# A change to a kernel

A Trainium2 kernel in raw Bass. Each change is traced through the code before it is run; then its result is given, and at the end why.

## The inputs

From the reference program:

~~~python
D_MODEL = 1024
BATCH = 1
SEQ = 512
DEPTH = 1
CONV_WIDTH = 512
CONV_KERNEL = 31
N_HEADS = 8
QK_NOPE_DIM = 64
QK_ROPE_DIM = 32
V_HEAD_DIM = 64
Q_LORA_RANK = 384
KV_LORA_RANK = 256
ROPE_THETA = 10000.0
Q_BLOCK = 128
QK_HEAD_DIM = QK_NOPE_DIM + QK_ROPE_DIM
MLA_WIDTH = N_HEADS * V_HEAD_DIM
D_FF = 2816
FFN_KERNEL = 3
N_BRANCHES = 2
NORM_EPS = 1e-6
IN_SPLITS = (2 * CONV_WIDTH, Q_LORA_RANK, KV_LORA_RANK, QK_ROPE_DIM, N_BRANCHES * D_MODEL)
D_IN = 2 * CONV_WIDTH + Q_LORA_RANK + KV_LORA_RANK + QK_ROPE_DIM + N_BRANCHES * D_MODEL
ATT_HEADS = 8
ATT_HEAD_DIM = 128
KV_LATENT = 256
IDX_HEADS = 8
IDX_DIM = 64
TOPK_MAX = 256
ATT_SCALE = ATT_HEAD_DIM ** -0.5
INDEX_SCALE = (IDX_HEADS ** -0.5) * (IDX_DIM ** -0.5)
DN_HEADS = 8
DN_DK = 128
DN_DV = 128
CONV_WIDTH_2 = 4
CHUNK = 64
N_GROUPS = 4
EXPERTS_PER_GROUP = 8
N_EXPERTS = N_GROUPS * EXPERTS_PER_GROUP
EXPERT_TOPK = 2
EXPERT_FF = 512
MOE_BLOCK = 128
LN_EPS = 1e-5
RMS_EPS = 1e-6
N_IN = sum(COL_SIZES)
def setup_inputs(seed=0):
    out = dict(first_inputs(seed))
    for name, value in second_inputs(seed + 1).items():
        if name != "x":
            out[name + "_2"] = value
    return out
def setup_inputs(seed=0):
    import zlib
    import numpy as np
    out = dict(_drawn_inputs(seed))
    spreads = {}
    factors = {'norm1_g': 4.662,
     'conv_dw_b': 3.056,
     'conv_ln_g': 4.217,
     'conv_ln_b': 4.872,
     'b_conv_out': 3.364,
     'q_norm_g': 8.0,
     'kv_norm_g': 8.0,
     'norm2_g': 3.224,
     'ffn_dw_b': 3.06,
     'b_ada_2': 3.941,
     'kv_norm_g_2': 8.0,
     'dn_norm_g_2': 26.552}
    for name, (base, spread) in spreads.items():
        noise = np.random.default_rng([zlib.crc32(name.encode()), seed]).standard_normal(out[name].shape)
        drawn = base * np.exp(spread * noise) if base else spread * noise
        out[name] = jnp.asarray(drawn.astype(out[name].dtype))
    for name, factor in factors.items():
        out[name] = (out[name] * factor).astype(out[name].dtype)
    return out
~~~

## The kernel

This version passes the check below. Parts that the changes do not touch are left out, as marked.

~~~python
from contextlib import ExitStack
import numpy as np
import concourse.bass as bass
from concourse import mybir
ACT = mybir.ActivationFunctionType
ALU = mybir.AluOpType
AX = mybir.AxisListType
F32 = mybir.dt.float32
I32 = mybir.dt.int32
U32 = mybir.dt.uint32
P = 128
S = 512
# ... lines 13 to 15 left out
CW, CK = 512, 31
CT = CW // P
HPAD = CK // 2
# ... lines 19 to 21 left out
FT = FF // P
# ... lines 23 to 37 left out
        at = len(self.blocks)
# ... lines 39 to 43 left out
    def job(self, name, i, engine, blocks=None, shared=None):
# ... lines 45 to 69 left out
def plan_first(p):
# ... lines 71 to 73 left out
    for t in range(CT):
        p.job("cgate", t, "act", column_blocks("w_in", D, span(CW + t * P)))
        p.job("cval", t, "dve", column_blocks("w_in", D, span(t * P)))
# ... lines 77 to 143 left out
        for j, at in enumerate((C_WI, C_A, C_B)):
# ... lines 145 to 153 left out
    both = np.concatenate([gate[:, :, :half], up[:, :, :half], gate[:, :, half:], up[:, :, half:]], axis=2)
# ... lines 155 to 167 left out
VECS = {}
def vec_layout():
    at = 0
    for name, n in (("norm1_g", 8), ("conv_dw_w", CT * CK), ("conv_dw_b", CT), ("conv_ln_g", CT),
                    ("conv_ln_b", CT), ("b_conv_out", 8), ("q_norm_g", 3), ("kv_norm_g", 2),
# ... lines 173 to 176 left out
        VECS[name] = (at, n)
# ... lines 178 to 180 left out
def vec_array(inputs):
    out = np.zeros((P, NVEC), np.float32)
    def put(name, a):
        at, n = VECS[name]
# ... lines 185 to 187 left out
    for name, n in (("norm1_g", 8), ("conv_dw_b", CT), ("conv_ln_g", CT), ("conv_ln_b", CT),
# ... lines 189 to 192 left out
    put("conv_dw_w", inputs["conv_dw_w"][0].reshape(CK, CT, P).transpose(2, 1, 0).reshape(P, -1))
# ... lines 194 to 205 left out
class Core:
    def __init__(self, nc, ctx, plan, args):
# ... lines 208 to 214 left out
        self.vecs = self.sb("vecs", [P, NVEC])
# ... lines 216 to 230 left out
    def sem(self, name):
        if name not in self.sems:
            self.sems[name] = self.ctx.enter_context(self.nc.semaphore(name))
        return self.sems[name]
    def vec(self, name, i=0):
        at = VECS[name][0] + i
        return self.vecs[:, at:at + 1]
    def view(self, at, *shape):
        n = int(np.prod(shape))
        assert at + n <= ARENA, (at, n)
        v = self.arena[:, at:at + n]
        if len(shape) == 2:
            return v.rearrange("p (a b) -> p a b", a=shape[0])
        if len(shape) == 3:
            return v.rearrange("p (a b c) -> p a b c", a=shape[0], b=shape[1])
        return v
# ... lines 247 to 254 left out
    def put_away(self, name, i):
        who, value = self.plan.emptied[name, i]
        return self.sem("emptied_" + who), value
# ... lines 258 to 260 left out
    def weight(self, at, n=1):
# ... lines 262 to 268 left out
X_, H_, BIG_ = 0, 4096, 8192
U_ = BIG_ + FT * S
CV_ = U_ + CT * (S + CK - 1)
C_ = CV_ + CT * S
# ... lines 273 to 276 left out
O_ = TMP_ + 6 * S
# ... lines 278 to 283 left out
def first_pe(c, pe):
    x, h = c.view(X_, DT, S), c.view(H_, DT, S)
    qn, kvn = c.view(C_, 3, S), c.view(C_ + 3 * S, 2, S)
    qT, kT, v = c.view(BIG_, H1, S), c.view(BIG_ + 4096, H1, S), c.view(BIG_ + 8192, TT, S)
# ... lines 288 to 290 left out
    cv, mg, act = c.view(CV_, CT, S), c.view(BIG_, DT, S), c.view(BIG_, FT, S)
# ... lines 292 to 295 left out
            pe.wait_ge(*c.bank_free(name, i))
        bank, at = c.bank(name, i), c.plan.first[name, i]
        for k in range(tiles):
            if k == 0 or (at + k) % CHUNK == 0:
                pe.wait_ge(*c.landed(at + k))
            if ready:
                pe.wait_ge(c.sem(ready), k + 1)
            m = pe.matmul(bank, c.weight(at + k), rhs(k), start=k == 0, stop=k == tiles - 1)
        m.then_inc(c.sem("job_done"), 1)
    def column_sum(name, k, tiles):
        if k == 0 and c.reused(name, 0):
            pe.wait_ge(*c.bank_free(name, 0))
        squares[0] += 1
        pe.wait_ge(c.sem("squares"), squares[0])
        m = pe.matmul(c.bank(name, 0), c.ones[:, :], sq[:, k % 4, :], start=k == 0, stop=k == tiles - 1)
        m.then_inc(c.sem("job_done") if k == tiles - 1 else sq_used, 1)
    def column_sums(name, tiles):
        for k in range(tiles):
            column_sum(name, k, tiles)
    pe.wait_ge(c.sem("constants"), 2)
    column_sums("ss1", DT)
    pe.wait_ge(c.sem("h1"), DT)
    for t in range(CT):
        gemm("cgate", t, lambda k: h[:, k, :], DT)
        gemm("cval", t, lambda k: h[:, k, :], DT)
    for t in range(3):
        gemm("qc", t, lambda k: h[:, k, :], DT)
    for t in range(2):
        gemm("kvc", t, lambda k: h[:, k, :], DT)
    column_sums("ssq", 3)
    gemm("kr", 0, lambda k: h[:, k, :], DT)
    column_sums("sskv", 2)
    for i in range(H1):
        gemm("uq", i, lambda k: qn[:, k, :], 3, ready=None if i else "qn")
    pe.wait_ge(c.sem("kvn"), 2)
    for i in range(H1 // 2):
        gemm("uk", i, lambda k: kvn[:, k, :], 2)
    for t in range(TT):
        pe.wait_ge(*c.bank_free("v", t))
        bank = c.bank("v", t)
        pe.wait_ge(*c.landed(c.plan.first["v", t]))
        for k in range(2):
            m = pe.matmul(bank, kvn[:, k, t * P:(t + 1) * P],
                          c.weight(c.plan.first["v", t] + 4 * k, 4), start=k == 0, stop=k == 1)
        m.then_inc(c.sem("job_done"), 1)
    n = H1 * TT
    pe.wait_ge(c.sem("kr_spread"), H1)
    pe.wait_ge(*c.put_away("v", TT - 1))
    for i in range(n + 2):
        if i < n:
            hd, t = i // TT, i % TT
            pe.wait_ge(*c.bank_free("sc", i))
            bank = c.bank("sc", i)
            pe.wait_ge(*c.put_away("uq", hd))
            pe.wait_ge(*c.put_away("uk", hd // 2))
            pe.matmul(bank, qT[0:96, hd, t * P:(t + 1) * P], kT[0:96, hd, :], start=True, stop=True) \
                .then_inc(c.sem("job_done"), 1)
        if 1 <= i <= n:
            pe.wait_ge(*c.bank_free("pt", i - 1))
            bank = c.bank("pt", i - 1)
            pe.wait_ge(*c.put_away("sc", i - 1))
            for k in range(TT):
                m = pe.transpose(bank[:, k * P:(k + 1) * P], prob[:, (i - 1) % 2, k * P:(k + 1) * P], c.ident[:, :])
            m.then_inc(c.sem("job_done"), 1)
        if i >= 2:
            j = i - 2
            hd = j // TT
            pe.wait_ge(*c.bank_free("pv", j))
            bank = c.bank("pv", j)
            pe.wait_ge(*c.put_away("pt", j))
            for k in range(TT):
                m = pe.matmul(bank[:, 0:VD], probT[:, j % 2, k, :], v[:, k, hd * VD:(hd + 1) * VD],
                              start=k == 0, stop=k == TT - 1)
            m.then_inc(c.sem("job_done"), 1)
    for t in range(TT):
        pe.wait_ge(*c.bank_free("ot", t))
        bank = c.bank("ot", t)
        pe.wait_ge(*c.put_away("pv", n - TT + t))
        for j in range(TT):
            m = pe.transpose(bank[:, j * P:(j + 1) * P], o[:, t, j * P:(j + 1) * P], c.ident[:, :])
# ... lines 376 to 382 stand in the diff
    for t in range(DT):
        gemm("g1", t, lambda k: h[:, k, :], DT)
        if t == 0:
            column_sums("cvar", CT)
        gemm("g2", t, lambda k: h[:, k, :], DT)
        gemm("co", t, lambda k: cv[:, k, :], CT, ready=None if t else "cn")
        pe.wait_ge(*c.put_away("ot", TT - 1))
        gemm("mo", t, lambda k: oT[:, k, :], TT)
    pe.wait_ge(*c.put_away("mo", DT - 1))
    for t in range(DT):
        gemm("wo", t, lambda k: mg[:, k, :], DT)
        if t >= 2:
            column_sum("ss2", t - 2, DT)
    for k in (DT - 2, DT - 1):
        column_sum("ss2", k, DT)
    for t in range(FT):
        gemm("fg", t, lambda k: h[:, k, :], DT, ready=None if t else "h2")
        gemm("fu", t, lambda k: h[:, k, :], DT)
    pe.wait_ge(c.sem("act"), FT)
    for t in range(DT):
        gemm("fd", t, lambda k: act[:, k, :], FT)
        if t >= 2:
            column_sum("ssf", t - 2, DT)
    for k in (DT - 2, DT - 1):
        column_sum("ssf", k, DT)
def first_act(c, a):
    x, h = c.view(X_, DT, S), c.view(H_, DT, S)
    qc, kvc, kr = c.view(C_, 3, S), c.view(C_ + 3 * S, 2, S), c.view(C_ + 5 * S, S)
    qT, kT, v = c.view(BIG_, H1, S), c.view(BIG_ + 4096, H1, S), c.view(BIG_ + 8192, TT, S)
    sq, tmp, rstd = c.view(SQ_, 4, S), c.view(TMP_, 6, S), c.view(RS_, S)
    prob, probT = c.view(TMP_, 2, S), c.view(TMP_ + 2 * S, 2, S)
    o, oT, cv = c.view(O_, TT, S), c.view(C_, TT, S), c.view(CV_, CT, S)
    nmax, rsum = c.view(SM_, 4), c.view(SM_ + 4, 4)
    eps = c.cons[:, 0:1]
    used = [0]
    def squares(source, tiles, before=lambda k: None, tables=False):
        for k in range(tiles):
            if tables and k == tiles - 1:
                a.activation(nmax[:, 3:4], eps, ACT.Sqrt)
            before(k)
            if k >= 4:
                used[0] += 1
                a.wait_ge(c.sem("squares_used"), used[0])
            a.activation(sq[:, k % 4, :], source(k), ACT.Square).then_inc(c.sem("squares"), 1)
        used[0] += tiles - 1 - max(tiles - 4, 0)
    def root(name, width, out=None):
        a.wait_ge(*c.finished(name, 0))
        bank = c.bank(name, 0)
        a.activation(rstd if out is None else out, bank, ACT.Sqrt, bias=eps, scale=1.0 / width) \
            .then_inc(c.emptied("act", name, 0), 1)
    a.wait_ge(c.sem("vectors"), 16)
    a.wait_ge(c.sem("constants"), 2)
    for k in range(2):
        a.wait_ge(c.sem(f"x{k}"), 16)
    squares(lambda k: x[:, k, :], DT)
    a.wait_ge(c.sem("angle"), 1)
    a.activation(c.view(TAB_, S)[64:P], c.view(TAB_, S)[64:P], ACT.Sin).then_inc(c.sem("table"), 1)
    root("ss1", D)
    for t in range(CT):
        a.wait_ge(*c.finished("cgate", t))
        bank = c.bank("cgate", t)
        if t >= 2:
            a.wait_ge(*c.put_away("cval", t - 2))
        a.activation(tmp[:, t % 2, :], bank, ACT.Sigmoid).then_inc(c.emptied("act", "cgate", t), 1)
    for t in range(3):
        a.wait_ge(*c.finished("qc", t))
        bank = c.bank("qc", t)
        a.activation(sq[:, t, :], bank, ACT.Square).then_inc(c.sem("squares"), 1)
        a.activation(qc[:, t, :], bank, ACT.Copy).then_inc(c.emptied("act", "qc", t), 1)
    used[0] += 2
    a.wait_ge(c.sem("h1"), DT)
    for t in range(2):
        a.wait_ge(*c.finished("kvc", t))
        bank = c.bank("kvc", t)
        a.activation(kvc[:, t, :], bank, ACT.Copy).then_inc(c.emptied("act", "kvc", t), 1)
    root("ssq", QR)
    a.drain()
    for t in range(2):
        a.activation(sq[:, t, :], kvc[:, t, :], ACT.Square).then_inc(c.sem("squares"), 1)
    used[0] += 1
# ... lines 463 to 505 left out
    squares(lambda k: cv[:, k, :], CT, lambda k: a.wait_ge(c.sem("centred"), k + 1))
# ... lines 507 to 510 left out
    for k in range(CT):
        a.wait_ge(c.sem("scaled"), k + 1)
        a.activation(cv[:, k, :], cv[:, k, :], ACT.Silu, bias=c.vec("conv_ln_b", k), scale=c.vec("conv_ln_g", k)) \
            .then_inc(c.sem("cn"), 1)
    for t in range(DT):
        if t:
            a.wait_ge(*c.finished("g1", t))
            bank = c.bank("g1", t)
            if t >= 2:
                a.wait_ge(*c.put_away("co", t - 2))
            a.activation(tmp[:, t % 2, :], bank, ACT.Sigmoid).then_inc(c.emptied("act", "g1", t), 1)
        a.wait_ge(*c.finished("g2", t))
        bank = c.bank("g2", t)
        if t >= 2:
            a.wait_ge(*c.put_away("mo", t - 2))
        a.activation(tmp[:, 2 + t % 2, :], bank, ACT.Sigmoid).then_inc(c.emptied("act", "g2", t), 1)
    modulation_act(c, a)
    squares(lambda k: x[:, k, :], DT, lambda k: a.wait_ge(*c.put_away("wo", k)), True)
    a.wait_ge(c.sem("scaled"), CT)
    root("ss2", D)
    for t in range(FT):
        for j, name in enumerate(("fg", "fu")):
            f = t + j * FT
            a.wait_ge(*c.finished(name, t))
            bank = c.bank(name, t)
            if t >= 2:
                a.wait_ge(c.sem("act"), t - 1)
            w = VECS["ffn_dw_w"][0] + 3 * f
            a.activation(tmp[:, 2 * (t % 2) + j, :], bank, ACT.Identity, bias=c.vec("ffn_dw_b", f),
                         scale=c.vecs[:, w + 1:w + 2]).then_inc(c.sem("middle_tap"), 1)
        a.wait_ge(*c.put_away("fg", t))
        a.activation(tmp[:, 2 * (t % 2), :], tmp[:, 2 * (t % 2), :], ACT.Silu).then_inc(c.sem("gate_silu"), 1)
    squares(lambda k: x[:, k, :], DT, lambda k: a.wait_ge(*c.put_away("fd", k)), True)
    a.wait_ge(c.sem("h2"), DT)
    root("ssf", D)
def first_dve(c, v):
    x, h = c.view(X_, DT, S), c.view(H_, DT, S)
    qc, kvc, kr = c.view(C_, 3, S), c.view(C_ + 3 * S, 2, S), c.view(C_ + 5 * S, S)
    qT = c.view(BIG_, H1, S)
    u, cv = c.view(U_, CT, S + CK - 1), c.view(CV_, CT, S)
    tmp, rstd, tab = c.view(TMP_, 6, S), c.view(RS_, S), c.view(TAB_, S)
    rstd_kv = c.view(TMP_ + 2 * S, S)
    probT, o = c.view(TMP_ + 2 * S, 2, S), c.view(O_, TT, S)
    mg, act = c.view(BIG_, DT, S), c.view(BIG_, FT, S)
    nmax, rsum, rinv = c.view(SM_, 4), c.view(SM_ + 4, 4), c.view(SM_ + 8, 4)
    def rows_times_root(out, source, gain, tiles, name, root):
        for k in range(tiles):
            v.scalar_tensor_tensor(out[:, k, :], source[:, k, :], c.vec(gain, k), root, ALU.mult, ALU.mult) \
                .then_inc(c.sem(name), 1)
    v.wait_ge(c.sem("vectors"), 16)
    v.wait_ge(c.sem("positions"), 16)
    ang, turns = tmp[64:P, 0, :], tmp[64:P, 1, :]
    v.tensor_copy(turns, c.view(TMP_ + 2 * S, S)[64:P].bitcast(I32))
    v.drain()
    v.tensor_scalar(ang, turns, c.vec("freq")[64:P], None, ALU.mult)
    v.drain()
    v.tensor_scalar(turns, ang, 1.0 / TWO_PI, c.vec("turn")[64:P], ALU.mult, ALU.add)
    v.drain()
    v.tensor_scalar(turns, turns, 12582912.0, None, ALU.add)
    v.drain()
    v.tensor_scalar(turns, turns, -12582912.0, None, ALU.add)
    v.drain()
    for part in (6.28125, 0.0019340515136718750, 1.2556138e-6):
        v.scalar_tensor_tensor(ang, turns, -part, ang, ALU.mult, ALU.add)
        v.drain()
    v.tensor_scalar(ang, ang, c.vec("phase")[64:P], float(np.float32(3.1415925)), ALU.add, ALU.min)
    v.drain()
    v.tensor_scalar(tab[64:P], ang, -float(np.float32(3.1415925)), None, ALU.max).then_inc(c.sem("angle"), 1)
    v.wait_ge(c.sem("x0"), 16)
    v.wait_ge(c.sem("x1"), 16)
    v.wait_ge(*c.put_away("ss1", 0))
    v.reciprocal(rstd, rstd)
    v.drain()
    rows_times_root(h, x, "norm1_g", DT, "h1", rstd)
    v.wait_ge(c.sem("pads"), 1)
    for t in range(CT):
        v.wait_ge(*c.finished("cval", t))
        bank = c.bank("cval", t)
        v.wait_ge(*c.put_away("cgate", t))
        v.tensor_tensor(u[:, t, HPAD:HPAD + S], bank, tmp[:, t % 2, :], ALU.mult) \
            .then_inc(c.emptied("dve", "cval", t), 1)
# ... lines 592 to 598 stand in the diff
                    v.tensor_scalar(cv[:, t, :], u[:, t, 0:S], w, c.vec("conv_dw_b", t), ALU.mult, ALU.add)
                else:
                    m = v.scalar_tensor_tensor(cv[:, t, :], u[:, t, j:j + S], w, cv[:, t, :], ALU.mult, ALU.add)
                    if j == CK - 1:
                        m.then_inc(c.sem("conv"), 1)
            v.drain()
            yield
    taps = conv_taps()
    def rotate(bank, out, scale):
        v.scalar_tensor_tensor(out[64:96], bank[64:96], scale, tab[64:96], ALU.mult, ALU.mult)
        m = v.scalar_tensor_tensor(tmp[64:96, 5, :], bank[96:P], scale, tab[96:P], ALU.mult, ALU.mult)
        return m
    for _ in range(12):
        next(taps)
    v.wait_ge(c.sem("table"), 1)
    v.wait_ge(*c.put_away("ssq", 0))
    v.reciprocal(rstd, rstd)
    v.drain()
    rows_times_root(qc, qc, "q_norm_g", 3, "qn", rstd)
    v.wait_ge(*c.finished("kr", 0))
    bank = c.bank("kr", 0)
    rotate(bank, kr, 1.0).then_inc(c.emptied("dve", "kr", 0), 1)
    v.drain()
    v.tensor_tensor(kr[64:96], kr[64:96], tmp[64:96, 5, :], ALU.add).then_inc(c.sem("kr_turned"), 1)
    v.wait_ge(*c.put_away("sskv", 0))
    v.reciprocal(rstd_kv, rstd_kv)
    v.drain()
    rows_times_root(kvc, kvc, "kv_norm_g", 2, "kvn", rstd_kv)
    for i in range(H1):
        v.wait_ge(*c.finished("uq", i))
        bank = c.bank("uq", i)
        v.wait_ge(c.sem("q_plain"), i + 1)
        rotate(bank, qT[:, i, :], (NOPE + ROPE) ** -0.5)
        v.drain()
        v.tensor_tensor(qT[64:96, i, :], qT[64:96, i, :], tmp[64:96, 5, :], ALU.add) \
            .then_inc(c.emptied("dve", "uq", i), 1)
        v.drain()
        next(taps)
    n = H1 * TT
    for i in range(n + 2):
        if i < n:
            v.wait_ge(*c.finished("sc", i))
            bank = c.bank("sc", i)
            v.tensor_reduce(nmax[:, i % 4:i % 4 + 1], bank, AX.X, ALU.max, negate=True).then_inc(c.sem("nmax"), 1)
        if 1 <= i <= n and i % 2 == 0:
            j = i - 1
            v.wait_ge(*c.finished("pt", j))
            bank = c.bank("pt", j)
            if j >= 2:
                v.wait_ge(*c.finished("pv", j - 2))
            v.tensor_copy(probT[:, j % 2, :], bank).then_inc(c.emptied("dve", "pt", j), 1)
        if i >= 2:
            j = i - 2
            hd, t = j // TT, j % TT
            v.wait_ge(*c.put_away("sc", j))
            v.reciprocal(rinv[:, j % 4:j % 4 + 1], rsum[:, j % 4:j % 4 + 1])
            v.drain()
            v.wait_ge(*c.finished("pv", j))
            bank = c.bank("pv", j)
            v.tensor_scalar(o[:, t, hd * VD:(hd + 1) * VD], bank[:, 0:VD], rinv[:, j % 4:j % 4 + 1], None, ALU.mult) \
                .then_inc(c.emptied("dve", "pv", j), 1)
        if i % 2 == 0:
            next(taps, None)
    for _ in taps:
        pass
    v.wait_ge(*c.put_away("cmean", 0))
    for k in range(CT):
        v.tensor_tensor(cv[:, k, :], cv[:, k, :], tmp[:, 4, :], ALU.subtract).then_inc(c.sem("centred"), 1)
    v.wait_ge(*c.put_away("cvar", 0))
    v.reciprocal(rstd, rstd)
    v.drain()
    for k in range(CT):
        v.tensor_tensor(cv[:, k, :], cv[:, k, :], rstd, ALU.mult).then_inc(c.sem("scaled"), 1)
    v.wait_ge(*c.put_away("ot", TT - 1))
    for t in range(DT):
        v.wait_ge(*c.finished("co", t))
        bank = c.bank("co", t)
        v.wait_ge(*c.put_away("g1", t))
        v.scalar_tensor_tensor(mg[:, t, :], bank, c.vec("b_conv_out", t), tmp[:, t % 2, :], ALU.add, ALU.mult) \
            .then_inc(c.emptied("dve", "co", t), 1)
        v.wait_ge(*c.finished("mo", t))
        bank = c.bank("mo", t)
        v.wait_ge(*c.put_away("g2", t))
        v.tensor_tensor(tmp[:, 4, :], bank, tmp[:, 2 + t % 2, :], ALU.mult)
        v.drain()
        v.tensor_tensor(mg[:, t, :], mg[:, t, :], tmp[:, 4, :], ALU.add).then_inc(c.emptied("dve", "mo", t), 1)
        v.drain()
    for t in range(DT):
        v.wait_ge(*c.finished("wo", t))
        bank = c.bank("wo", t)
        v.tensor_tensor(x[:, t, :], x[:, t, :], bank, ALU.add).then_inc(c.emptied("dve", "wo", t), 1)
    v.wait_ge(*c.put_away("ss2", 0))
    v.reciprocal(rstd, rstd)
    v.drain()
    rows_times_root(h, x, "norm2_g", DT, "h2", rstd)
    ada = modulation(c, v)
    for t in range(FT):
        for j, name in enumerate(("fg", "fu")):
            f = t + j * FT
            w = VECS["ffn_dw_w"][0] + 3 * f
            out = tmp[:, 2 * (t % 2) + j, :]
            v.wait_ge(*c.finished(name, t))
            bank = c.bank(name, t)
            v.wait_ge(c.sem("middle_tap"), 2 * t + j + 1)
            v.scalar_tensor_tensor(out[:, 1:S], bank[:, 0:S - 1], c.vecs[:, w:w + 1], out[:, 1:S], ALU.mult, ALU.add)
            v.drain()
            v.scalar_tensor_tensor(out[:, 0:S - 1], bank[:, 1:S], c.vecs[:, w + 2:w + 3], out[:, 0:S - 1],
                                   ALU.mult, ALU.add).then_inc(c.emptied("dve", name, t), 1)
        v.drain()
        v.wait_ge(c.sem("gate_silu"), t + 1)
        v.tensor_tensor(act[:, t, :], tmp[:, 2 * (t % 2), :], tmp[:, 2 * (t % 2) + 1, :], ALU.mult) \
            .then_inc(c.sem("act"), 1)
        for _ in range(MOD_TILES * (t + 1) // FT - MOD_TILES * t // FT):
            next(ada, None)
    for _ in ada:
        pass
    for t in range(DT):
        v.wait_ge(*c.finished("fd", t))
        bank = c.bank("fd", t)
        v.tensor_tensor(x[:, t, :], x[:, t, :], bank, ALU.add).then_inc(c.emptied("dve", "fd", t), 1)
    v.wait_ge(*c.put_away("ssf", 0))
    v.reciprocal(rstd, rstd)
    v.drain()
    for k in range(DT):
        v.scalar_tensor_tensor(h[:, k, :], x[:, k, :], c.cons[:, 4 + k:5 + k], rstd, ALU.mult, ALU.mult) \
# ... lines 724 to 729 stand in the diff
        g.tensor_copy(kT[64:96, h, :], kr[64:96]).then_inc(c.sem("kr_spread"), 1)
HA, AD = 8, 128
CKV = 256
IH, ID = 8, 64
TOPK = 128
ATT_SCALE = AD ** -0.5
INDEX_SCALE = IH ** -0.5 * ID ** -0.5
DH = 8
NE, NG, EG, EF = 32, 4, 8, 512
SLOTS = 64
OVER = 16
NB = NE + OVER
ALPHA = 2.0 ** 0.25
LN_EPS = 1e-5
SET_ASIDE = -1e30
FUTURE = -1e38
TAKEN = -3e38
C_QA = 0
C_CK = C_QA + HA * AD
C_QI = C_CK + CKV
C_KI = C_QI + IH * ID
C_WI = C_KI + ID
C_DN = C_WI + IH
C_A = C_DN + 3 * D
C_B = C_A + DH
C_Z = C_B + DH
C_G = C_Z + D
DC_ORDER = tuple(range(8, 16)) + tuple(range(8)) + tuple(range(16, 24))
BLK = 32
def decays_at(i):
    return {10: (0, 2), 11: (4, 6), 12: (1, 3), 13: (5, 7)}.get(i, ())
def queries_at(i):
    return {13: (0, 2), 14: (4, 6), 16: (1, 3), 17: (5, 7)}.get(i, ())
def place(b):
    return b // 2 + 4 * (b % 2)
def plan_second(p):
    w = "w_in_2"
    p.job("ki", 0, "act", column_blocks(w, D, ("pair", C_KI, C_KI)))
    for t in range(4):
        p.job("qi", t, "act", column_blocks(w, D, span(C_QI + t * P)))
    p.align(8)
    small = p.weights(column_blocks(w, D, ("small",)))
    for t in range(TT):
        p.job("sm", t, "act", shared=(small, 8))
    for t in range(2):
        p.job("ck", t, "act", column_blocks(w, D, span(C_CK + t * P)))
    p.job("ssck", 0, "act")
    for i in range(3 * IH):
        p.job("is", i, "act")
    for h in range(HA):
        p.job("qa", h, "act", column_blocks(w, D, span(C_QA + h * P)))
    for h in range(HA):
        p.job("kh", h, "act", [("w_uk_2", h * 2 + k, ("head",)) for k in range(2)])
    for f in range(2):
        p.align(8)
        v = p.weights([("w_uv_2", (4 * f + j) * 2 + k, ("head",)) for k in range(2) for j in range(4)])
        for t in range(TT):
            p.job("vh", f * TT + t, "act", shared=(v, 8))
    n = HA * TT
    for i in range(n + 2):
        if i < n:
            p.job("s2", i, "dve")
        if 1 <= i <= n:
            p.job("p2", i - 1, "act")
        if i >= 2:
            p.job("o2", i - 2, "dve")
            if (i - 2) % HA == HA - 1:
                for f in range(2):
                    p.job("y2", (i - 2) // HA * 2 + f, "act")
    for i, t in enumerate(DC_ORDER):
        p.job("dc", t, "dve", column_blocks(w, D, span(C_DN + t * P)))
        if 2 <= i < 18:
            p.job("l2", DC_ORDER[i - 2], "act")
        if i == 3:
            p.job("G", 0, "act")
        for b in decays_at(i):
            p.job("gb", b, "act")
            p.job("kk", b, "dve")
        for b in queries_at(i):
            p.job("qk", b, "dve")
# ... lines 810 to 911 left out
        bank, at = c.bank(name, i), c.plan.first[name, i]
# ... lines 913 to 1158 left out
def second_act(c, a):
# ... lines 1160 to 1166 left out
    sem = c.sem
# ... lines 1168 to 1248 left out
        for at, of in ((Y0_, YC_), (X0_, XC_)):
# ... lines 1250 to 1255 left out
    for i, t in enumerate(DC_ORDER):
        a.wait_ge(*c.finished("dc", t))
        bank = c.bank("dc", t)
        w = VECS["conv_w_2"][0] + 4 * t
        if i >= 16:
            a.wait_ge(c.sem("q_decayed"), i - 15)
        a.activation(qkv[:, t, :], bank, ACT.Copy, scale=c.vecs[:, w + 3:w + 4]).then_inc(sem("last_tap"), 1)
# ... lines 1263 to 1360 left out
def second_dve(c, v):
# ... lines 1362 to 1366 left out
    sm, sem = c.small, c.sem
# ... lines 1368 to 1379 left out
    for k in range(2):
        v.scalar_tensor_tensor(ck[:, k, :], ck[:, k, :], c.vec("kv_norm_g_2", k), rstd, ALU.mult, ALU.mult) \
# ... lines 1382 to 1458 left out
        at = table + 8 * (b // 2) + 4 * (b % 2) + j
# ... lines 1460 to 1493 left out
    def block_inverses():
# ... lines 1495 to 1500 left out
        for r in range(BLK - 1):
            n, w = BLK - 1 - r, r + 1
            now = product[:, 0:n * w].rearrange("p (a b) -> p a b", a=n)
            rows = inv[:, r + 1:, 0:w]
            v.tensor_tensor(now, lower[:, r, r + 1:].unsqueeze(2).to_broadcast([P, n, w]),
                            inv[:, r, 0:w].unsqueeze(1).to_broadcast([P, n, w]), ALU.mult)
            v.drain()
            v.tensor_tensor(rows, rows, now, ALU.subtract)
# ... lines 1509 to 1516 left out
    for i, t in enumerate(DC_ORDER):
# ... lines 1518 to 1524 left out
        w = VECS["conv_w_2"][0] + 4 * t
        for s in (1, 2, 3):
            m = v.scalar_tensor_tensor(qkv[:, t, s:S], bank[:, 0:S - s], c.vecs[:, w + 3 - s:w + 4 - s],
# ... lines 1528 to 1625 left out
    for b in range(2 * TT):
# ... lines 1627 to 1629 left out
        v.scalar_tensor_tensor(q[:, g0:g0 + 4, t * P:(t + 1) * P], wide(bank), c.vec("dn_norm_g_2"),
# ... lines 1631 to 1658 left out
    for k in range(DT):
        v.scalar_tensor_tensor(x[:, k, :], x[:, k, :], c.vec("ln_g_2", k), rs, ALU.mult, ALU.mult)
    v.drain()
    for k in range(DT):
        v.tensor_scalar(x[:, k, :], x[:, k, :], c.vec("ln_b_2", k), None, ALU.add)
# ... lines 1664 to 1720 left out
        for at, cmp, ch, st in ((A5_ + 512 * (n % 2), ALU.is_gt, 1, -1), (QK_ + 512 * b, ALU.is_ge, -1, 1)):
# ... lines 1722 to 1733 left out
ADA_ = U_
MOD_TILES = 6 * D // P
def modulation(c, v):
# ... lines 1737 to 1745 left out
    v.wait_ge(c.sem("vectors"), 16)
    at, n = VECS["b_ada_2"]
    v.tensor_tensor(c.mod[:, :], c.mod[:, :], c.vecs[:, at:at + n], ALU.add)
# ... lines 1749 to 1752 left out
    at, n = VECS["norm_f_g"]
    v.tensor_tensor(c.cons[:, 4:4 + DT], c.mod[:, 8:16], c.vecs[:, at:at + n], ALU.mult).then_inc(c.sem("mod"), 1)
# ... lines 1755 to 2192 left out
    for at, name in ((LNG_, "ln_g_row"), (LNB_, "ln_b_row")):
# ... lines 2194 to 2198 left out
def constants_pool(c, g):
    g.memset(c.cons[:, 0:1], EPS)
    g.memset(c.view(U_, CT * (S + CK - 1)), 0.0).then_inc(c.sem("pads"), 1)
# ... lines 2202 to 2205 left out
def program(nc, plan, args):
    with ExitStack() as ctx:
# ... lines 2208 to 2239 left out
        def _(sp):
# ... lines 2241 to 2243 left out
            sp.dma_start(c.vecs[:, :], args["vecs"]).then_inc(c.sem("vectors"), 16)
# ... lines 2245 to 2253 left out
def kernel(**inputs):
# ... lines 2255 to 2259 left out
    arrays = {
        "xT": inputs["x"][0].T.reshape(DT, P, S).transpose(1, 0, 2),
        "vecs": vec_array(inputs),
# ... lines 2263 to 2282 left out
~~~

## The check

Each version is built for the chip and then run in the instruction-level simulator with its race detector on. The run must end, and the outputs must be finite and agree with the reference within bounds. A version can fail by a data race, a semaphore race, a deadlock, NaN or inf, wrong values, a read of memory that it has not written, or a refusal by the build. The simulator fills memory that was never written with NaN and refuses most reads of bytes that still belong to an earlier tile.

## Change 1, to the kernel above

~~~diff
--- before.py
+++ after.py
@@ -376,7 +376,8 @@
         m.then_inc(c.sem("job_done"), 1)
     pe.wait_ge(*c.bank_free("cmean", 0))
     bank = c.bank("cmean", 0)
-    pe.wait_ge(c.sem("conv"), CT)
+    pe.wait_ge(c.sem("conv"), CT - 1)
+    pe.wait_ge(c.sem("conv_last"), 1)
     for k in range(CT):
         m = pe.matmul(bank, c.ones[:, :], cv[:, k, :], start=k == 0, stop=k == CT - 1)
     m.then_inc(c.sem("job_done"), 1)
@@ -592,7 +593,7 @@
     v.drain()
     def conv_taps():
         for j in range(CK):
-            for t in range(CT):
+            for t in range(CT - 1):
                 w = VECS["conv_dw_w"][0] + t * CK + j
                 w = c.vecs[:, w:w + 1]
                 if j == 0:
@@ -724,6 +725,23 @@
             .then_inc(c.sem("final_scaled"), 1)
     rows_times_root(x, x, "norm_f_g", DT, "block1", rstd)
 def first_pool(c, g):
+    u, cv = c.view(U_, CT, S + CK - 1), c.view(CV_, CT, S)
+    t = CT - 1
+    g.wait_ge(c.sem("vectors"), 16)
+    g.wait_ge(*c.put_away("cval", t))
+    for j in range(CK):
+        w = VECS["conv_dw_w"][0] + t * CK + j
+        w = c.vecs[:, w:w + 1]
+        if j == 0:
+            m = g.tensor_scalar(cv[:, t, :], u[:, t, 0:S], w, c.vec("conv_dw_b", t), ALU.mult, ALU.add)
+        else:
+            now = c.view(BIG_ + 10240 + j % 2 * S, S)
+            g.tensor_scalar(now, u[:, t, j:j + S], w, None, ALU.mult)
+            g.drain()
+            m = g.tensor_tensor(cv[:, t, :], cv[:, t, :], now, ALU.add)
+        if j == CK - 1:
+            m.then_inc(c.sem("conv_last"), 1)
+        g.drain()
     kT, kr = c.view(BIG_ + 4096, H1, S), c.view(C_ + 5 * S, S)
     g.wait_ge(c.sem("kr_turned"), 1)
     for h in range(H1):
~~~

### Trace

1. The diff, hunk by hunk.
- `first_pe`: the wait `conv >= CT` becomes `conv >= CT - 1` plus `conv_last >= 1`, before the `cmean` matmuls over `cv`.
- `conv_taps` on Vector: the channel loop shrinks from 4 tiles to 3, leaving `u[:, 3]` and `cv[:, 3]` alone.
- `first_pool`: 31 taps for tile 3 run ahead of the `kr_spread` copies. They read `u[:, 3]` and `vecs`, write `cv[:, 3]` and two scratch rows at `BIG_ + 10240 + j % 2 * S`, and signal `conv_last`.

2. Semaphore counts. Vector increments `conv` when `j == CK - 1`, once each for t = 0, 1, 2, so it ends at 3 and `CT - 1 = 3` is met. `conv_last` gets one increment, at j = 30, and one wait for 1. Only one engine raises each name in the printed lines, so no other increment can stand in for it. Whether a line left out also waits for `conv` to reach 4 cannot be read here; the printed waits on it are only the one in `first_pe`.

3. Does the generator still yield as its callers expect? The loop over t sits inside the loop over j, and `yield` follows the inner loop, so there are still 31 yields: 12 from the first block, 8 in the `uq` loop, and the rest through `next(taps, None)` and `for _ in taps`. The unguarded `next(taps)` calls total 20, below 31.

4. Are the bytes of `u[:, 3]` there when Pool reads them? At j = 0 the slice is 0:512, at j = 15 it is 15:527, at j = 30 it is 30:542; a row is 512 + 30 = 542 wide, so all stay inside. The middle 15:527 comes from Vector's `u[:, t, HPAD:HPAD + S]` write with `.then_inc(c.emptied("dve", "cval", t), 1)`, and Pool waits on `c.put_away("cval", t)` with t = 3. The pads come from Pool's own memset. Pool program order alone would not be relied on, but Vector waits `c.sem("pads"), 1` before its `cval` loop, and Pool waits on Vector's result, so the memset has completed too.

5. Scalars: `w` and `conv_dw_b` lie in `vecs`, loaded by the DMA that raises `vectors` by 16; Pool has its own `g.wait_ge(c.sem("vectors"), 16)`. Column `t * CK + j` runs from 93 to 123, inside the 124 columns of `conv_dw_w`, and the host layout puts channel tile before tap, matching Vector's indexing.

6. Tap hazards on Pool. At j = 0 a `tensor_scalar` writes `cv[:, 3]` and `g.drain()` follows. At j = 1 `now` is row 1 of the scratch, written by `tensor_scalar`, then `g.drain()`, then `tensor_tensor` reads `now` and `cv`, then `g.drain()`. At j = 2 row 0 is first written. At j = 3 row 1 is written again, whose reader at j = 1 is two drains back. At j = 30 row 0 is used and the last add raises `conv_last`. Could one Pool instruction read another's unfinished output? The Trainium skill's GPSIMD page warns that consecutive Pool instructions are no barrier between its cores, and its PSUM page describes a drain as waiting until the engine is fully idle. Every dependent pair has such a drain between, and each core reads only its own partitions here, since every operand spans all 128 partitions from zero.

7. Does the scratch overlap something live? `U_ = BIG_ + FT * S` with `D_FF` 2816 gives FT = 22, so BIG_ spans 11264 columns. `qT` is 0..4096, `kT` 4096..8192, `v` 8192..10240 (TT·S = 2048). Scratch is 10240..10752 and 10752..11264, ending exactly at `U_`. `mg` is 0..4096. `act` covers all 22 tiles, with tiles 20 and 21 on the scratch. Those are written in the feed-forward loop, after `wo`, after `mo`, after the `cmean` matmuls, which wait on `conv_last`; the last read of the scratch is that very add, and earlier reads were drained. That ordering holds.

8. Readers of `cv[:, 3]`. PE reads it after `conv_last`. Vector's in-place subtract waits on `put_away("cmean", 0)`, which follows the PE sum, so Pool's writes precede it through PE and Scalar. Scalar's squares wait on `centred`. No engine other than Pool touches tile 3 earlier in printed lines.

9. A later writer of `u`: `ADA_ = U_`, used by `modulation`. Previously Vector itself read all of `u`; now Pool reads tile 3. Is Vector's later use ordered behind Pool? `modulation(c, v)` is created after `ss2`, well after the `cmean` chain. `modulation_act` follows the `g2` loop, whose matmuls PE issues after the `cmean` wait. The bodies that fill ADA_ are left out.

10. Deadlock. Pool now delays its `kr_turned` wait until after 31 taps. PE blocks on `kr_spread >= H1` before the scores. Pool's taps need only `vectors` and `cval` 3, whose producers (PE, Scalar's `cgate`, Vector) all precede any wait on `kr_spread`. Vector's later `sc` wait needs PE, which needs Pool, which needs nothing further from Vector but `kr_turned`, raised before that loop. No cycle. `kr` at `C_ + 5 * S` lies above `oT`, which covers `C_` to `C_ + 4 * S`, so the later copy still reads valid data.

11. Operands. All are fp32 in SBUF, with no PSUM operand on Pool. The multiply and add forms are the `tensor_scalar` and `tensor_tensor` forms, two inputs at most, and PSUM stays with the other engines. Splitting multiply and add adds no meaningful error at fp32. Sharing the port pair with Vector costs time only.

12. Weighing: no printed line leaves an access unordered, a count unmet, or an address wrong. The riskiest new access is Pool's read of `u[:, 3]` and write of `cv[:, 3]` against PE; `g.wait_ge(*c.put_away("cval", t))` and `pe.wait_ge(c.sem("conv_last"), 1)` close them. The residual risk is a left-out wait on `conv`, or a left-out fill of ADA_. The forecast is a pass.

Verdict before the run: it passes the check (chance of passing: 87 in 100).

### Result

The version passed the check.

## Why change 1 passed

A near version failed with a data race:

~~~text
RaceCondition: Serialization hazard (Pool instruction with Q7 core 4 reading SBUF partitions 64-79 then Pool instruction with Q7 core 0 reading SBUF partitions 64-79): the earlier instruction is Pool instruction #70 and engine Pool is only synchronized with Pool instructions through #69 when the current instruction issues; two Q7 cores both reading, or both writing, the same 16 SBUF partitions at the same time can corrupt data and hang the Pool engine (seen on trn2 hardware). Make the Pool engine wait for the earlier instruction's completion before it issues the current one.
Earlier instruction:
[cut]
~~~

From that version to this one:

~~~diff
--- before.py
+++ after.py
@@ -740,7 +740,7 @@
             g.drain()
             m = g.tensor_tensor(cv[:, t, :], cv[:, t, :], now, ALU.add)
-        if j < CK - 1:
-            g.drain()
-    m.then_inc(c.sem("conv_last"), 1)
+        if j == CK - 1:
+            m.then_inc(c.sem("conv_last"), 1)
+        g.drain()
     kT, kr = c.view(BIG_ + 4096, H1, S), c.view(C_ + 5 * S, S)
     g.wait_ge(c.sem("kr_turned"), 1)
~~~

The weakest place is the join between the taps and the older copies. Each tap starts at partition 0, so core 4 serves partitions 64-79. The next Pool compute instruction, `g.tensor_copy(kT[64:96, h, :], kr[64:96])`, starts at 64, so core 0 serves 64-79. Only `g.drain()` after the last tap stands between them. `g.wait_ge(c.sem("kr_turned"), 1)` does not help: Vector raises `kr_turned` from the `kr` result, not from `conv_last`.

The near version skipped that drain when j = 30 (`if j < CK - 1`). Its message names core 4 then core 0 reading 64-79, with Pool synchronized only through #69 and the earlier instruction being #70. Likely the pair is the last `tensor_tensor` and the first `kr` copy; the listing is cut. The rule, two cores on the same 16 partitions at once, comes from the message; the count from the start partition is a settled fact.

In the kernel before the change, the Pool work printed ahead of these copies is two memsets, of `c.cons[:, 0:1]` and of the `pads` area, both starting at partition 0; four lines of `constants_pool` are left out. Vector waits for `pads` before its `cval` loop and raises `kr_turned` later, so that wait covered the `pads` memset. The other hand-offs close through `put_away("cval", t)` and `conv_last`. The simulator pass does not settle the chip (not run).

The trace in hindsight. Step 6 comes nearest: it lists the drains after the taps at j = 0 and j = 1, but not the one that the code has after j = 30, and it tests only dependent pairs among the taps. No step examined the last tap against the `kr` copy, whose start partition changes the core map, so the main risk was left unargued. Step 12 is wrong to name the `u[:, 3]` and `cv[:, 3]` accesses as the riskiest.

Step 6 is false in "two drains back": between the add at j = 1 and the write at j = 3 there are three drains, the end of j = 1 and both in j = 2. That does not affect its conclusion.

Steps 2 and 9 left doubts about unprinted waits on `conv` and the ADA_ fills; the simulator run shows no failure from either.

To carry over. When work is added on Pool ahead of existing Pool instructions, compare the start partitions of the last new and first old instruction; if they differ and their partitions overlap, find a wait or drain on Pool's own completion between them.
